# A change to a kernel

A Trainium2 kernel in raw Bass. Each change is traced through the code before it is run; then its result is given, and at the end why.

## The inputs

From the reference program:

~~~python
D_MODEL = 1024
BATCH = 1
SEQ = 512
DEPTH = 1
D_FF = 2816
ROPE_THETA = 10000.0
NORM_EPS = 1e-6
Q_BLOCK = 128
H_A = 8
Q_LORA = 384
KV_LORA = 256
D_NOPE = 64
D_ROPE_A = 32
D_V_A = 64
H_IDX = 8
D_IDX = 32
TOPK_MAX = 256
DIL_PAIRS = ((128, 1), (512, 4), (2048, 16))
N_GROUPS_B = 3
H_B = 4
D_HEAD_B = 64
N_MOD = 9
COLS = (Q_LORA, KV_LORA, D_ROPE_A, D_IDX, H_IDX, 3 * N_GROUPS_B * H_B * D_HEAD_B, 2 * D_MODEL)
D_IN = sum(COLS)
WIDTH_A = H_A * D_V_A
WIDTH_B = H_B * D_HEAD_B
D_MIX = D_MODEL
EPS = 1e-6
MLA_HEADS = 8
MLA_QK_NOPE = 64
MLA_QK_ROPE = 32
MLA_QK_DIM = MLA_QK_NOPE + MLA_QK_ROPE
MLA_V_DIM = 64
MLA_Q_RANK = 256
MLA_KV_RANK = 128
MLA_WIDTH = MLA_HEADS * MLA_V_DIM
ATTN_BLOCK = 128
RET_HEADS = 8
RET_HEAD_DIM = 64
RET_WIDTH = RET_HEADS * RET_HEAD_DIM
RET_CHUNK = 128
IN_SPLITS = (
    MLA_Q_RANK,
    MLA_KV_RANK,
    MLA_QK_ROPE,
    RET_WIDTH, RET_WIDTH, RET_WIDTH, RET_WIDTH,
)
IN_COLS = sum(IN_SPLITS)
PEER_HEADS = 8
PEER_N_KEYS = 128
def setup_inputs(seed=0):
    out = dict(first_inputs(seed))
    for name, value in second_inputs(seed + 1).items():
        if name != "x":
            out[name + "_2"] = value
    return out
def setup_inputs(seed=0):
    import zlib
    import numpy as np
    out = dict(_drawn_inputs(seed))
    spreads = {}
    factors = {'g_pre_ffn2': 2.712,
     'g_post_ffn2': 3.287,
     'g_q_norm_2': 8.0,
     'g_kv_norm_2': 5.061,
     'g_ret_norm_2': 18.271,
     'g_final_2': 7.821,
     'g_norm2_2': 5.245}
    for name, (base, spread) in spreads.items():
        noise = np.random.default_rng([zlib.crc32(name.encode()), seed]).standard_normal(out[name].shape)
        drawn = base * np.exp(spread * noise) if base else spread * noise
        out[name] = __import__('jax').numpy.asarray(drawn.astype(out[name].dtype))
    for name, factor in factors.items():
        out[name] = (out[name] * factor).astype(out[name].dtype)
    return out
~~~

## The kernel

This version passes the check below. Parts that the changes do not touch are left out, as marked.

~~~python
from contextlib import ExitStack
import numpy as np
import concourse.bass as bass
from concourse import mybir
F32 = mybir.dt.float32
F32R = mybir.dt.float32r
I32 = mybir.dt.int32
U32 = mybir.dt.uint32
ALU = mybir.AluOpType
ACT = mybir.ActivationFunctionType
AX = mybir.AxisListType
P = 128
S = 512
D = 1024
TT = S // P
# ... lines 16 to 22 left out
QL, KVL, NOPE, ROPE_A, DV = 384, 256, 64, 32, 64
HEADS = 8
IDX = 32
# ... lines 26 to 34 left out
DQ = NOPE + ROPE_A
# ... lines 36 to 57 left out
        at = sum(x.shape[1] for x in parts)
# ... lines 59 to 95 left out
        self.eng, self.sem, self.n = eng, sem, 0
# ... lines 97 to 102 left out
    nc.scalar.activation(stat, stat, ACT.Sqrt, scale=1.0 / n, bias=b.const("eps")).then_inc(rooted, 1)
class Bufs:
    def __init__(self, nc):
        self.nc, self.sems = nc, []
    def sem(self, name):
        self.sems.append(self.nc.alloc_semaphore(name))
        return self.sems[-1]
    def split_pair(self, own, name, chunks):
        return [own.enter_context(self.nc.sbuf_tensor(f"{name}_{part}", [P, chunks, S], F32R)) for part in ("hi", "lo")]
# ... lines 112 to 115 left out
def mm(nc, out, lhsT, rhs, start, stop):
    return nc.tensor.matmul(out, lhsT, rhs, start=start, stop=stop, skip_group_check=True)
def warm_up(nc, b, n):
    for _ in range(n):
        mm(nc, b.ps[:, 7, :], b.const("identity"), b.const("decay_mask"), True, True)
# ... lines 121 to 128 left out
        self.before, self.dmas_before = 0, 0
# ... lines 130 to 138 left out
        for at, k, src in srcs:
            w = src.shape[-1]
            sp.dma_start(self.raw[:, j, at:at + k * w].rearrange("p (k n) -> p k n", k=k), src).then_inc(self.arrived[j], 16)
    def round(self, act, n, j, dmas, width=SLOT, first=False):
# ... lines 143 to 146 left out
    def rest(self, dve, n, j, width=SLOT):
# ... lines 148 to 173 left out
            def _(sp):
                sp.dma_start(pos_i[0:TT, :], d["positions"].rearrange("a (i p) -> (a i) p", p=P)).then_inc(pos_in, 16)
                sp.dma_start(pos_i[TT:2 * TT, :],
                             d["positions_2"].rearrange("a (i p) -> (a i) p", p=P)).then_inc(pos_in, 16)
                sp.dma_start(b.consts[:, :], d["const_pack"][:, 0:CONSTS["keys"][0]]).then_inc(const_in, 16)
                prefetch(sp, range(0, 1))
                sp.wait_ge(vec_in, 16 * n_vec_dma)
                prefetch(sp, range(1, EARLY_SLOTS))
# ... lines 182 to 200 left out
            def _(pe):
                pe.wait_ge(const_in, 16)
                pe.wait_ge(pos_float, 1)
                ident = b.const("identity")
                nc.tensor.transpose(b.ps[:, 0, 0:2 * TT], pos_rows[:, :], ident[0:2 * TT, 0:2 * TT]).then_inc(cols_up, 1)
                pe.wait_ge(vec_in, 16 * n_vec_dma)
                nc.tensor.transpose(b.ps[:, 1, 0:NVEC], vec_rows[:, :], ident[0:NVEC, 0:NVEC]).then_inc(cols_up, 1)
                nc.tensor.transpose(b.ps[:, 2, 0:NMOD], bias_rows[:, :], ident[0:NMOD, 0:NMOD]).then_inc(cols_up, 1)
# ... lines 209 to 239 left out
MOD_W = 512
# ... lines 241 to 244 left out
def add_chunk(nc, b, dve, w, acc, c_at, part, before, terms=DC):
# ... lines 246 to 255 left out
        ins = mm(nc, ps[:, bass.ds(col + q, 1)], acc[:, q * P:(q + 1) * P], b.const("ones")[:, 0:1], True, True)
# ... lines 257 to 263 left out
    src, at = (d["w_mod"], n) if n < EARLY_1 else (d["w_ada_2"], n - EARLY_1)
# ... lines 265 to 270 left out
    N = EARLY_1 + EARLY_2
    with ExitStack() as own:
        acc = own.enter_context(nc.sbuf_tensor("mod_acc", [P, 2, MOD_W], F32))
        part = b.sem("mod_part")
# ... lines 275 to 279 left out
            def _(sp):
                sp.dma_start(b.x[:, :, :], d["x"].rearrange("a (i p) n -> p (a i) n", p=P)).then_inc(x_in, 16)
                for n in range(NSLOT, N):
                    sp.wait_ge(summed, n - NSLOT + 1)
                    load_early(sp, d, w, w_in, n)
                sp.wait_ge(x_in, 16)
# ... lines 286 to 301 left out
            def _(pe):
                for n in range(N):
                    pe.wait_ge(w_in[n % NSLOT], 16 * (n // NSLOT + 1))
                    for q in range(MOD_COLS):
                        for k in range(ON_DVE, DC):
                            c = (0 if n < EARLY_1 else DC) + k
                            mm(nc, b.ps[:, 1, n * MOD_COLS + q:n * MOD_COLS + q + 1],
                               w[:, n % NSLOT, k, q * P:(q + 1) * P], b.silu_c[:, c:c + 1], k == ON_DVE, k == DC - 1)
                    pe.wait_ge(part, (n + 1) * ON_DVE)
                    sum_columns(nc, b, acc[:, n % 2, :], b.ps[:, 0, :], n * MOD_COLS).then_inc(summed, 1)
# ... lines 312 to 315 left out
        flat = b.rows[:, :, :].rearrange("p a n -> p (a n)").rearrange("p (k n) -> p k n", n=MOD_W)
# ... lines 317 to 319 left out
        self.part = b.sem("late_part")
        self.summed = b.sem("late_summed")
        self.out = b.sem("late_out")
    def load(self, sp, block, c, j, at, first=False):
# ... lines 324 to 327 left out
    def add(self, dve, block, c, j, pair, first=False):
# ... lines 329 to 339 left out
        for block, lo, hi, at in ((0, 0, LATE_1, EARLY_1 * MOD_COLS),
                                  (1, LATE_1, LATE_1 + LATE_2, NMOD1 + EARLY_2 * MOD_COLS)):
# ... lines 342 to 347 left out
    N = LATE_1 + LATE_2
# ... lines 349 to 380 left out
            def _(pe):
                for c in (N - 2, N - 1):
                    late.sums(pe, c, c % 2)
                for n in range(12):
                    pe.wait_ge(diag_ready, n + 1)
                    if n >= 2:
                        pe.wait_ge(row_out, n - 1)
                    mm(nc, b.ps[:, 1 + n % 2, :], b.const("ones"), diag[:, n % 2, :, :].rearrange("p a c -> p (a c)"),
                       True, True).then_inc(row_up, 1)
            @block.scalar
            def _(act):
                for n in range(12):
                    act.wait_ge(row_up, n + 1)
                    nc.scalar.activation(b.rows[:, n // 2, (n % 2) * 512:(n % 2) * 512 + 512], b.ps[:, 1 + n % 2, :],
                                         ACT.Copy).then_inc(row_out, 1)
# ... lines 396 to 418 left out
            def _(sp):
                for n in range(2):
                    load(sp, n)
# ... lines 422 to 511 left out
        def _(sp):
            for m in range(2):
                job_slot(ws, sp, next_jobs, m)
        @block.scalar
        def _(act):
            for src, hi, _lo in chunks:
                nc.scalar.activation(hi, src, ACT.Copy).then_inc(hi_done, 1)
            for m in range(2):
                job_round(ws, act, next_jobs, m)
        @block.vector
        def _(dve):
            for n, (src, hi, lo) in enumerate(chunks):
                dve.wait_ge(hi_done, n + 1)
                nc.vector.tensor_tensor(lo, src, hi, ALU.subtract)
            for m in range(2):
                job_rest(ws, dve, next_jobs, m)
def gate_up_slot(ws, sp, n, j, wg, wu, at, first=False):
    cols = bass.ds(at, P)
    ws.load(sp, n, j, [(0, DC, wg[:, :, cols]), (DC * P, DC, wu[:, :, cols])], first)
def stage_swiglu(nc, b, tag, wg, wu, w_down, h_hi, h_lo, ws, late=None):
# ... lines 532 to 562 left out
                    def beside(at, j, first=False):
                        if late:
                            late.load(sp, part, at + c0, j, (at + (EARLY_2 if part else EARLY_1)) * MOD_W, first)
# ... lines 566 to 704 left out
        ws = WeightStream(nc, b, own, tag, own.enter_context(nc.sbuf_tensor(f"{tag}_w_raw", [P, 2, SLOT], F32)))
        wg = w_gate.rearrange("a (k p) n -> p (a k) n", p=P)
        wu = w_up.rearrange("a (k p) n -> p (a k) n", p=P)
        ws.first = [(32, SLOT)] * 2
# ... lines 709 to 714 left out
class ProjectWeights:
# ... lines 716 to 722 left out
    def load(self, sp, n):
        src, nk = self.sources[n]
        sp.dma_start(self.w[:, n % 2, 0:nk, 0:src.shape[-1]],
                     src.rearrange("(k p) n -> p k n", p=P)).then_inc(self.w_in[n % 2], 16)
def stage_project(nc, b, tag, jobs, weights, ropes=(), copies=(), beside=None):
    slots, w, w_in = 2, weights.w, weights.w_in
    with ExitStack() as own:
        tmp = own.enter_context(nc.sbuf_tensor(f"{tag}_tmp", [P, 4, 256], F32))
        multiplied = b.sem(f"{tag}_multiplied")
        def rope(dve, q):
            n, x1, x2, cos, sin, _d = ropes[q]
# ... lines 734 to 750 left out
        with nc.Block() as block:
            @block.sync
            def _(sp):
                for n in range(slots, len(jobs)):
                    sp.wait_ge(up, (n - slots + 1) * TT)
                    weights.load(sp, n)
            @block.tensor
            def _(pe):
                for n, (src, nk, lhsT, _s) in enumerate(jobs):
                    width = src.shape[-1]
# ... lines 761 to 770 left out
            def _(act):
                for n, (src, _n, _l, stores) in enumerate(jobs):
                    for i in acts:
                        act.wait_ge(up, n * TT + i + 1)
                        for dst, ps in stores(i, b.ps[:, (n % 2) * TT + i, 0:src.shape[-1]]):
                            ins = nc.scalar.activation(dst, ps, ACT.Copy)
                        ins.then_inc(out_act, 1)
# ... lines 778 to 796 left out
                def _(pool):
                    for dst, src in copies:
                        nc.gpsimd.tensor_copy(dst, src)
def job_slot(ws, sp, jobs, m):
    HALF = DC // 2
    src = jobs[m // 2][0].rearrange("(k p) n -> p k n", p=P)
# ... lines 803 to 811 left out
        ws = WeightStream(nc, b, inner, tag, inner.enter_context(nc.sbuf_tensor(f"{tag}_w_raw", [P, 2, SLOT], F32)))
        jobs = jobs_of(h)
        ws.first = [(16, DC // 2 * jobs[0][0].shape[-1])] * 2
        stage_norm_turn(nc, b, f"{tag}_nt", scale_at, shift_at, *h, prefetch=(ws, lambda sp, n: job_slot(ws, sp, jobs, n)),
                        post_row=post_row)
        stage_project_split(nc, b, tag, jobs, ws, ropes=ropes, norms=norms, norms_after=norms_after)
def stage_project_split(nc, b, tag, jobs, ws, add_row=None, ropes=(), norms=(), norms_after=0):
    HALF = DC // 2
    with ExitStack() as own:
# ... lines 821 to 824 left out
        stat = own.enter_context(nc.sbuf_tensor(f"{tag}_stat", [P, max(1, len(norms)), TT], F32))
# ... lines 826 to 829 left out
        inverted = b.sem(f"{tag}_inverted")
        n_slots = 2 * len(jobs)
        width = [job[0].shape[-1] for job in jobs]
# ... lines 833 to 837 left out
        def rope(dve, q):
# ... lines 839 to 851 left out
            nc.vector.tensor_tensor(x2, tmp(2), tmp(3), ALU.add).then_inc(rotated, 1)
# ... lines 853 to 855 left out
        def norm_roots(act):
            act.wait_ge(out_act, 2 * (norms_after + 1))
            act.wait_ge(out_dve, 2 * (norms_after + 1))
            for n, (t, w) in enumerate(norms):
                for i in range(TT):
                    if n:
                        act.wait_ge(squares, (n - 1) * TT + i + 1)
                    nc.scalar.activation(b.tok[:, i, 512:512 + w], t(i), ACT.Square,
                                         accum_out=stat[:, n, i:i + 1]).then_inc(squares, 1)
            for n, (t, w) in enumerate(norms):
                root_mean(nc, b, act, stat[:, n, :], w, squares, TT * len(norms), rooted)
        def norm_scale(dve):
            for n, (t, w) in enumerate(norms):
                dve.wait_ge(rooted, n + 1)
                nc.vector.reciprocal(stat[:, n, :], stat[:, n, :]).then_inc(inverted, 1)
                dve.wait_ge(inverted, n + 1)
# ... lines 872 to 887 left out
            def _(sp):
                for m in range(first, n_slots):
                    job_slot(ws, sp, jobs, m)
            @block.scalar
            def _(act):
                for m in range(n_slots + 2):
                    if first <= m < n_slots:
                        job_round(ws, act, jobs, m)
                    if m >= 2 and m % 2 == 0 and add_row is None:
                        evacuate(act, m // 2 - 1, (0, 2), lambda dst, ps: nc.scalar.activation(dst, ps, ACT.Copy), out_act)
                    if norms and m == 2 * norms_after + 3:
                        norm_roots(act)
# ... lines 900 to 919 left out
                def _(pool):
                    for n in range(len(jobs)):
                        at = slice(n * 512, (n + 1) * 512)
                        for i in range(TT):
                            pool.wait_ge(out_dve, n * TT + i + 1)
                            nc.gpsimd.tensor_tensor(b.x[:, i, at], b.x[:, i, at], b.tok[:, i, at], ALU.add)
# ... lines 926 to 942 left out
def stage_turn(nc, b, tag, jobs, prefetch=None):
# ... lines 944 to 947 left out
    with nc.Block() as block:
        if prefetch:
            @block.sync
            def _(sp):
                prefetch(sp)
        @block.tensor
        def _(pe):
            ident = b.const("identity")
            for n, (src, f, _d, _s) in enumerate(jobs):
                if n >= NB:
                    pe.wait_ge(out_act if n % 2 == 0 else out_dve, (n - NB) // 2 + 1)
                for i in range(TT):
                    ins = nc.tensor.transpose(b.ps[0:f, n % NB, i * P:(i + 1) * P], src(i), ident)
                ins.then_inc(turned, 1)
        @block.scalar
        def _(act):
            for n, (_src, f, dst, scale) in enumerate(jobs):
                if n % 2 == 0:
                    act.wait_ge(turned, n + 1)
                    nc.scalar.activation(dst, b.ps[0:f, n % NB, :], ACT.Copy,
                                         scale=1.0 if scale is None else scale).then_inc(out_act, 1)
        @block.vector
        def _(dve):
            for n, (_src, f, dst, scale) in enumerate(jobs):
                if n % 2:
                    dve.wait_ge(turned, n + 1)
                    if scale is None:
                        ins = nc.vector.tensor_copy(dst, b.ps[0:f, n % NB, :])
# ... lines 976 to 1083 stand in the diff
    with ExitStack() as own:
        neg = own.enter_context(nc.sbuf_tensor(f"{tag}_neg", [P, 2, width], F32))
        prob = own.enter_context(nc.sbuf_tensor(f"{tag}_prob", [P, 4, width], F32))
        prob_t = own.enter_context(nc.sbuf_tensor(f"{tag}_prob_t", [P, 4, width], F32))
        neg_max = own.enter_context(nc.sbuf_tensor(f"{tag}_neg_max", [P, N], F32))
        total = own.enter_context(nc.sbuf_tensor(f"{tag}_total", [P, N], F32))
        inverse = own.enter_context(nc.sbuf_tensor(f"{tag}_inverse", [P, N], F32))
        scores_up = b.sem(f"{tag}_pair_scores_up")
        biased = b.sem(f"{tag}_biased")
        exp_done = b.sem(f"{tag}_exp_done")
        inverted = b.sem(f"{tag}_inverted")
        scaled = b.sem(f"{tag}_scaled")
        prob_up = b.sem(f"{tag}_prob_turned")
        prob_out = b.sem(f"{tag}_prob_t_out")
        values_up = b.sem(f"{tag}_pair_values_up")
        value_out = b.sem(f"{tag}_value_out")
        flat = b.ps[:, :, :].rearrange("p k n -> p (k n)")
        size = [bias.shape[-1] for _p, bias, _v, _d in items]
        def turn_ps(n):
            return flat[:, 2048:2048 + size[n]]
        def score_ps(n):
            return flat[:, (n % 2) * 1024:(n % 2) * 1024 + size[n]]
        def value_ps(n):
            at = DV * (n % 2)
            return b.ps[at:at + DV, 6 + n % 2, 0:P]
        with nc.Block() as block:
            @block.tensor
            def _(pe):
                ident = b.const("identity")
                def scores(p):
                    if p >= 1:
                        pe.wait_ge(biased, 2 * p)
                    for one, two in zip(items[2 * p][0], items[2 * p + 1][0]):
                        for n, (col, cols, lhsT, rhs) in ((2 * p, one), (2 * p + 1, two)):
                            ins = mm(nc, score_ps(n)[:, col:col + cols], lhsT, rhs, True, True)
                    ins.then_inc(scores_up, 1)
                def turn(n):
                    pe.wait_ge(scaled, n + 1)
                    if n >= 1:
                        pe.wait_ge(prob_out, n)
                    for k in range(size[n] // P):
                        ins = nc.tensor.transpose(turn_ps(n)[:, k * P:(k + 1) * P], prob[:, n % 4, k * P:(k + 1) * P], ident)
                    ins.then_inc(prob_up, 1)
                def values(p):
                    pe.wait_ge(prob_out, 2 * p + 2)
                    if p >= 1:
                        pe.wait_ge(value_out, 2 * p)
                    for k in range(size[2 * p] // P):
                        for n in (2 * p, 2 * p + 1):
                            ins = mm(nc, value_ps(n), items[n][2][k], prob_t[:, n % 4, k * P:(k + 1) * P], k == 0,
                                     k == size[n] // P - 1)
                    ins.then_inc(values_up, 1)
                for p in range(NP + 2):
                    if p < NP:
                        scores(p)
                    if 0 <= p - 1 < NP:
                        turn(2 * p - 2)
                    if p >= 2:
                        values(p - 2)
                    if 0 <= p - 1 < NP:
                        turn(2 * p - 1)
            @block.vector
            def _(dve):
                if bias_in:
                    dve.wait_ge(bias_in, 16)
                for p in range(NP + 1):
                    for n in (2 * p, 2 * p + 1):
                        if p < NP:
                            dve.wait_ge(scores_up, p + 1)
                            if n >= 2:
                                dve.wait_ge(exp_done, n - 1)
                            nc.vector.tensor_tensor_reduce(neg[:, n % 2, 0:size[n]], score_ps(n), items[n][1], -scale, 3e38,
                                                           ALU.add, ALU.min, neg_max[:, n:n + 1]).then_inc(biased, 1)
                    if p >= 1:
                        n = 2 * p - 2
                        dve.wait_ge(prob_up, n + 1)
                        if p >= 3:
                            dve.wait_ge(values_up, p - 2)
                        nc.vector.tensor_copy(prob_t[:, n % 4, 0:size[n]], turn_ps(n)).then_inc(prob_out, 1)
                    for n in (2 * p, 2 * p + 1):
                        if p < NP:
                            dve.wait_ge(exp_done, n + 1)
                            nc.vector.reciprocal(inverse[:, n:n + 1], total[:, n:n + 1]).then_inc(inverted, 1)
                            dve.wait_ge(inverted, n + 1)
# ... lines 1168 to 1172 left out
            def _(act):
                for p in range(NP + 2):
                    for n in (2 * p, 2 * p + 1):
                        if p < NP:
                            act.wait_ge(biased, n + 1)
                            if n >= 4:
                                act.wait_ge(prob_up, n - 3)
                            nc.scalar.activation(prob[:, n % 4, 0:size[n]], neg[:, n % 2, 0:size[n]], ACT.Exp, bias=neg_max[:, n:n + 1],
                                                 scale=-1.0, accum_out=total[:, n:n + 1]).then_inc(exp_done, 1)
                    if 0 <= p - 1 < NP:
                        n = 2 * p - 1
                        act.wait_ge(prob_up, n + 1)
                        if p >= 3:
                            act.wait_ge(values_up, p - 2)
                        nc.scalar.activation(prob_t[:, n % 4, 0:size[n]], turn_ps(n), ACT.Copy).then_inc(prob_out, 1)
                    if p >= 2:
                        for n in (2 * p - 4, 2 * p - 3):
                            act.wait_ge(values_up, p - 1)
                            nc.scalar.activation(items[n][3], value_ps(n), ACT.Copy).then_inc(value_out, 1)
def stage_index_scores(nc, b, q_idx_t, k_idx_t, w_idx, score):
    FILL = -1e37
    items = [(i, h) for i in range(1, TT) for h in range(HEADS)]
    with ExitStack() as own:
# ... lines 1196 to 1199 left out
        with nc.Block() as block:
            @block.tensor
            def _(pe):
                for n, (i, h) in enumerate(items):
                    if n >= 4:
                        pe.wait_ge(relu_done, n - 3)
                    at = 32 * (h % 4)
                    mm(nc, b.ps[:, n % 4, 0:(i + 1) * P], q_idx_t[at:at + 32, h // 4, i * P:(i + 1) * P],
                       k_idx_t[at:at + 32, 0:(i + 1) * P], True, True).then_inc(up, 1)
            @block.scalar
            def _(act):
                for n, (i, h) in enumerate(items):
                    act.wait_ge(up, n + 1)
                    if n >= 2:
                        act.wait_ge(added, n - 1)
                    nc.scalar.activation(relu[:, n % 2, 0:(i + 1) * P], b.ps[:, n % 4, 0:(i + 1) * P], ACT.Relu,
                                         scale=(IDX * HEADS) ** -0.5).then_inc(relu_done, 1)
            @block.vector
            def _(dve):
# ... lines 1219 to 1229 left out
                dve.wait_ge(added, len(items))
# ... lines 1231 to 1233 left out
class Selection:
    def __init__(self, nc, b, own, score):
        self.nc, self.score, self.done = nc, score, 0
        self.best = own.enter_context(nc.sbuf_tensor("idx_best", [P, 2, 8], F32))
        self.link = Chain(None, b.sem("select_chain"))
    def rounds(self, dve, count):
# ... lines 1240 to 1243 left out
        for _ in range(min(count, (TT - 1) * EACH - self.done)):
# ... lines 1245 to 1251 left out
def stage_gated_up(nc, b, d, parts, h, o_a, o_b, z, ws, next_jobs):
# ... lines 1253 to 1256 left out
    with ExitStack() as own:
# ... lines 1258 to 1261 left out
        part = b.tok[:, 2:4, :].rearrange("p j (g n) -> p j g n", g=2)
# ... lines 1263 to 1267 left out
        with nc.Block() as block:
# ... lines 1269 to 1302 left out
            def _(act):
                for src, hi, _lo in chunks:
                    nc.scalar.activation(hi, src, ACT.Copy).then_inc(split_hi, 1)
# ... lines 1306 to 1308 left out
                for m in range(DC):
# ... lines 1310 to 1321 left out
                    nc.scalar.activation(z[0][:, m, :], part[:, j, 0, :], ACT.Copy).then_inc(z_hi_done, 1)
                job_round(ws, act, next_jobs, 1)
            @block.vector
            def _(dve):
                for n, (src, hi, lo) in enumerate(chunks):
                    dve.wait_ge(split_hi, n + 1)
                    nc.vector.tensor_tensor(lo, src, hi, ALU.subtract).then_inc(split_lo, 1)
# ... lines 1329 to 1346 left out
            def _(pool):
                for m in range(DC):
                    z_m = part[:, m % 2, 0, :]
                    pool.wait_ge(read, 2 * (m + 1))
                    nc.gpsimd.tensor_tensor(z_m, z_m, part[:, m % 2, 1, :], ALU.add).then_inc(z_sum, 1)
                    pool.wait_ge(z_sum, m + 1)
                    pool.wait_ge(z_hi_done, m + 1)
                    nc.gpsimd.tensor_tensor(z[1][:, m, :], z_m, z[0][:, m, :], ALU.subtract).then_inc(z_done, 1)
# ... lines 1355 to 1364 left out
        score_up = b.sem("ret_score_up")
# ... lines 1366 to 1373 left out
        inverted = b.sem("ret_inverted")
# ... lines 1375 to 1378 left out
        def score_ps(j, half):
            return b.ps[:, 2 * (j % 2) + half, 0:S - j * P]
        with nc.Block() as block:
            @block.sync
            def _(sp):
                at = CONSTS["head_mean"][0]
                sp.dma_start(heads[:, :], const_pack[:, at:at + 2 * P]).then_inc(heads_in, 16)
            @block.tensor
            def _(pe):
                def scores(p, tiles):
                    for j in tiles:
                        for half in range(2):
                            n = p * 2 * TT + 2 * j + half
                            at = DH * half
                            if n >= 4:
                                pe.wait_ge(masked, n - 3)
                            mm(nc, score_ps(j, half), k_t[at:at + DH, p, j * P:(j + 1) * P], q_t[at:at + DH, p, j * P:S],
                               True, True).then_inc(score_up, 1)
                def values(p):
                    pe.wait_ge(masked, (p + 1) * 2 * TT)
                    if p >= 2:
                        pe.wait_ge(normed, p - 1)
                    for j in range(TT):
                        for half in range(2):
                            h, at = 2 * p + half, DH * half
                            ins = mm(nc, b.ps[at:at + DH, 4 + p % 2, j * P:S], v[:, j, h * DH:(h + 1) * DH],
                                     kept[:, p % 2, half, j, 0:S - j * P], j == 0, j == TT - 1)
                    ins.then_inc(y_up, 1)
# ... lines 1407 to 1493 left out
def stage_peer(nc, b, d, h, out):
# ... lines 1495 to 1533 left out
    feat = b.feat[:, :, :].rearrange("p a n -> p (a n)")
# ... lines 1535 to 1559 left out
    with ExitStack() as own:
        def sb(name, shape, dt=F32):
            return own.enter_context(nc.sbuf_tensor(name, shape, dt))
# ... lines 1563 to 1615 left out
        exp_done = b.sem("peer_exp_done")
# ... lines 1617 to 1649 left out
        with nc.Block() as block:
# ... lines 1651 to 1765 left out
            def _(dve):
# ... lines 1767 to 1943 left out
                for i in range(ND):
# ... lines 1945 to 1947 left out
                    nc.vector.tensor_tensor(b.x[:, i, :], b.x[:, i, :], b.tok[:, i, :], ALU.add).then_inc(added, 1)
# ... lines 1949 to 1952 left out
            def _(act):
                def u_round(n):
# ... lines 1955 to 1959 left out
                    nc.scalar.activation(u_hi[:, n % 2, :, :].rearrange("p k c -> p (k c)"),
                                         u_raw[:, n // 2 % 2, n % 2, :, :].rearrange("p k c -> p (k c)"),
                                         ACT.Copy).then_inc(u_hi_done, 1)
                def v_round(m):
# ... lines 1964 to 1966 left out
                    nc.scalar.activation(v_hi[:, m % 2, :], v_raw[m // 2 % 2][:, m % 2, :], ACT.Copy).then_inc(v_hi_done, 1)
                def w_round(m):
# ... lines 1969 to 1971 left out
                    nc.scalar.activation(w_hi[:, m % 2, :], slots[(KEPT + m) % NS], ACT.Copy).then_inc(w_hi_done, 1)
# ... lines 1973 to 1979 left out
                def q_cols(g):
# ... lines 1981 to 1983 left out
                    nc.scalar.activation(q_ring[:, g % 4, :], b.ps[:, 6 + g % 2, :], ACT.Copy).then_inc(q_out, 1)
                def score_cols(g):
                    act.wait_ge(s_up, g + 1)
                    nc.scalar.activation(s[:, :, g, :], b.ps[:, g % 2, :].rearrange("p (i k) -> p i k", i=TT),
                                         ACT.Copy).then_inc(s_out, 1)
                def list_cols(i):
                    act.wait_ge(list_up, i + 1)
                    nc.scalar.activation(lists_t[:, i, :, :].rearrange("p a t -> p (a t)"), b.ps[:, 4, 0:3 * P],
                                         ACT.Copy).then_inc(list_out, 1)
                def exps(i):
                    act.wait_ge(routed, whole_at[i])
                    nc.scalar.activation(lists[:, i % 2, 2, :], lists[:, i % 2, 2, :], ACT.Exp).then_inc(exp_done, 1)
                def gate_cols(n):
# ... lines 1997 to 2004 left out
                    nc.scalar.activation(dst, b.ps[:, gate_banks[n % 4], :].rearrange("p (t k) -> p t k", t=BATCH),
                                         ACT.Copy).then_inc(gate_out, 1)
                    if q == PER_CHUNK - 1:
# ... lines 2008 to 2012 left out
                        nc.scalar.activation(near, stage[c % 2][:, KEPT:KEPT + QUAD, :], ACT.Copy).then_inc(gate_near, 1)
                u_round(0)
                u_round(1)
                nc.scalar.activation(iota_ps, b.const("iota"), ACT.Copy).then_inc(keys_up, 1)
                act.wait_ge(sub_up, 1)
                nc.scalar.activation(sub_keys_t.rearrange("p g k -> p (g k)"), b.ps[:, 5, 0:2 * P],
                                     ACT.Copy).then_inc(sub_out, 1)
# ... lines 2020 to 2026 left out
                nc.scalar.activation(keys_ps, keys[:, :], ACT.Copy).then_inc(keys_up, 1)
# ... lines 2028 to 2050 left out
                def square(n, i):
                    act.wait_ge(added, n + 1)
                    nc.scalar.activation(feat[:, i * D:(i + 1) * D], b.x[:, i, :], ACT.Square,
                                         accum_out=b.stat[:, i:i + 1]).then_inc(squares, 1)
                    act.wait_ge(squares, n + 1)
                    nc.scalar.activation(b.stat[:, i:i + 1], b.stat[:, i:i + 1], ACT.Sqrt, scale=1.0 / D,
                                         bias=b.const("eps")).then_inc(rooted, 1)
# ... lines 2058 to 2075 left out
            def _(pe):
                ident = b.const("identity")
# ... lines 2078 to 2111 left out
                def sums_of(m):
# ... lines 2113 to 2115 left out
                    for i in range(ND):
                        tok = slice(i * P, (i + 1) * P)
# ... lines 2118 to 2175 left out
def cols3(t, i, c0, heads, width):
    return t[:, i, c0:c0 + heads * width].rearrange("p (h c) -> p h c", c=width)
def job_ropes(b, n, t, c0, heads, pos, decay=None, width=DH, at=0, half=DH // 2, table=ROPE_A // 2):
    out = []
    for i in range(TT):
        v = cols3(t, i, c0, heads, width)
        cos = b.cos[:, pos * TT + i, table:table + half].unsqueeze(1).to_broadcast([P, heads, half])
        sin = b.sin[:, pos * TT + i, table:table + half].unsqueeze(1).to_broadcast([P, heads, half])
        factors = decay and (v, b.const(decay)[:, i * HEADS:(i + 1) * HEADS].unsqueeze(2).to_broadcast([P, HEADS, DH]))
        out.append((n, v[:, :, at:at + half], v[:, :, at + half:at + 2 * half], cos, sin, factors))
    return out
def shared_ropes(b, n, t, c0, pos):
    half = ROPE_A // 2
    at = slice(pos * TT, (pos + 1) * TT)
    return [(n, t[:, :, c0:c0 + half], t[:, :, c0 + half:c0 + 2 * half], b.cos[:, at, 0:half], b.sin[:, at, 0:half], None)]
def mixer_one(nc, b, d):
    w_in = d["w_in"].rearrange("a k n -> (a k) n")
    HQ = GRP * HB
    with ExitStack() as mix:
        latents = mix.enter_context(ExitStack())
        lat = latents.enter_context(nc.sbuf_tensor("latents", [P, TT, C_QKV], F32))
        oa_t = b.tok[:, 0:2, :].rearrange("p a (c n) -> p (a c) n", n=S)
        score = b.tok[:, 0:2, :].rearrange("p a (c n) -> p (a c) n", n=S)
        selection = Selection(nc, b, latents, score)
        ob_t = b.tok[:, 2, :].rearrange("p (c n) -> p c n", n=S)
        with ExitStack() as dil:
            qk = dil.enter_context(nc.sbuf_tensor("dil_qk", [P, TT, 2 * HQ * DH], F32))
            v = dil.enter_context(nc.sbuf_tensor("dil_v", [P, TT, HQ * DH], F32))
            def jobs_of(h):
                def plain(k, i):
                    return h[0][:, k, i * P:(i + 1) * P], h[1][:, k, i * P:(i + 1) * P]
                def strided(k, r):
                    return h[0][:, k, r:S:TT], h[1][:, k, r:S:TT]
                jobs = []
                for n in range(3):
                    at = C_QKV + 512 * n
                    jobs.append((w_in[:, at:at + 512], plain,
                                 lambda i, ps, n=n: [(qk[:, i, 512 * n:512 * n + 512], ps)]))
                for at, w in ((0, 512), (512, C_QKV - 512)):
                    jobs.append((w_in[:, at:at + w], plain, lambda i, ps, at=at, w=w: [(lat[:, i, at:at + w], ps)]))
# ... lines 2216 to 2227 left out
            with ExitStack() as att:
                qk_t = att.enter_context(nc.sbuf_tensor("dil_qk_t", [P, HQ, S], F32))
                bias = att.enter_context(nc.sbuf_tensor("dil_bias", [P, TT, S + 2 * P], F32))
                bias_in = b.sem("dil_bias_in")
                with ExitStack() as index:
# ... lines 2233 to 2239 left out
                    def load_first(sp):
                        weights.load_first(sp)
                        sp.dma_start(bias[:, :, :], d["dilated_bias"].rearrange("p (r n) -> p r n", r=TT)).then_inc(bias_in, 16)
# ... lines 2243 to 2256 left out
                items = []
# ... lines 2258 to 2275 left out
        with ExitStack() as dsa:
            q_t = dsa.enter_context(nc.sbuf_tensor("dsa_q_t", [DQ, HEADS, S], F32))
            k_t = dsa.enter_context(nc.sbuf_tensor("dsa_k_t", [DQ, HEADS, S], F32))
            v = dsa.enter_context(nc.sbuf_tensor("dsa_v", [P, TT, HEADS * DV], F32))
            with ExitStack() as prep:
# ... lines 2281 to 2298 left out
                jobs.append((w_uk, 2, from_kv,
                             lambda i, ps: [(cols3(kk, i, 0, HEADS, DQ)[:, :, 0:NOPE],
                                             ps.rearrange("p (h c) -> p h c", c=NOPE))]))
                jobs.append((w_uv, 2, from_kv, lambda i, ps: [(v[:, i, :], ps)]))
                ropes = []
                for n in range(2):
                    ropes += job_ropes(b, n, q, 384 * n, 384 // DQ, 0, None, DQ, NOPE, ROPE_A // 2, 0)
                copies = [(cols3(kk, i, 0, HEADS, DQ)[:, :, NOPE:DQ],
                           lat[:, i, C_KR:C_KR + ROPE_A].unsqueeze(1).to_broadcast([P, HEADS, ROPE_A])) for i in range(TT)]
                stage_project(nc, b, "uq1", jobs, weights, ropes, copies, lambda dve, n: selection.rounds(dve, (4, 4, 5, 3, 0)[n + 1]))
                jobs = []
                for src, dst in ((q, q_t), (kk, k_t)):
# ... lines 2311 to 2319 stand in the diff
        ws.before, ws.dmas_before, ws.first = 2 * DC, 32 * DC, True
        jobs = output_jobs(b, d["w_o"].rearrange("a k n -> (a k) n"), z)
        with ExitStack() as gated:
            h = b.split_pair(gated, "gated_h", DC)
            o_a = b.split_pair(gated, "branch_a", 4)
# ... lines 2325 to 2343 stand in the diff
            w = (i + 1) * P
# ... lines 2345 to 2351 stand in the diff
        y_t = b.tok[:, :, :].rearrange("p i (a n) -> p (i a) n", n=S)
        lat = mix.enter_context(nc.sbuf_tensor("latents2", [P, TT, C2_RET], F32))
        with ExitStack() as heads:
            rq = heads.enter_context(nc.sbuf_tensor("ret_q", [P, TT, RW], F32))
            rk = heads.enter_context(nc.sbuf_tensor("ret_k", [P, TT, RW], F32))
            rv = heads.enter_context(nc.sbuf_tensor("ret_v", [P, TT, RW], F32))
            rg = heads.enter_context(nc.sbuf_tensor("ret_g", [P, TT, RW], F32))
            def jobs_of(h):
                def plain(k, i):
                    return h[0][:, k, i * P:(i + 1) * P], h[1][:, k, i * P:(i + 1) * P]
                jobs = []
                for n, t in enumerate((rq, rk, rv, rg)):
                    at = C2_RET + n * RW
                    jobs.append((w_in[:, at:at + RW], plain, lambda i, ps, t=t: [(t[:, i, :], ps)]))
# ... lines 2366 to 2371 left out
            with ExitStack() as ret:
                q_t = ret.enter_context(nc.sbuf_tensor("ret_q_t", [P, 4, S], F32))
                k_t = ret.enter_context(nc.sbuf_tensor("ret_k_t", [P, 4, S], F32))
# ... lines 2375 to 2379 left out
        with ExitStack() as mla:
            q_t = mla.enter_context(nc.sbuf_tensor("mla_q_t", [DQ, HEADS, S], F32))
            k_t = mla.enter_context(nc.sbuf_tensor("mla_k_t", [DQ, HEADS, S], F32))
            v = mla.enter_context(nc.sbuf_tensor("mla_v", [P, TT, HEADS * DV], F32))
            with ExitStack() as prep:
# ... lines 2385 to 2410 left out
                for n in range(2):
                    ropes += job_ropes(b, n, q, 384 * n, 384 // DQ, 1, None, DQ, NOPE, ROPE_A // 2, 0)
                copies = [(cols3(kk, i, 0, HEADS, DQ)[:, :, NOPE:DQ],
                           lat[:, i, C2_KR:C2_KR + ROPE_A].unsqueeze(1).to_broadcast([P, HEADS, ROPE_A]))
# ... lines 2415 to 2417 left out
                for src, dst in ((q, q_t), (kk, k_t)):
                    jobs += [(lambda i, h=h, src=src: src[:, i, h * DQ:(h + 1) * DQ], DQ, dst[:, h, :], None)
                             for h in range(HEADS)]
                stage_turn(nc, b, "mlaqk", jobs)
            with ExitStack() as att:
                bias = att.enter_context(nc.sbuf_tensor("mla_bias", [P, S + P], F32))
                with nc.Block() as block:
                    @block.vector
                    def _(dve):
                        nc.vector.memset(bias[:, 0:S - P], 0.0)
                        nc.vector.tensor_copy(bias[:, S - P:S], b.const("causal_bias"))
                latent_pairs(nc, b, "mla", q_t, k_t, v, lambda i: bias[:, S - (i + 1) * P:S], y_t[:, 0:4, :])
        y = b.split_pair(mix, "y", DC)
        ws = WeightStream(nc, b, mix, "o2", b.feat_slots)
        ws.first = True
        jobs = output_jobs(b, d["w_out_2"].rearrange("a k n -> (a k) n"), y)
        stage_split(nc, b, "y_split", [(y_t, *y)], ws, jobs)
        stage_project_split(nc, b, "o2", jobs, ws, add_row=3)
def peer(nc, b, d, out):
    with ExitStack() as own:
        h = b.split_pair(own, "query_h", DC)
        stage_norm_turn(nc, b, "nt5", 4, 12, *h, keep_tokens=b.tok[:, TT - 1, :])
        stage_peer(nc, b, d, h, out)
def build_program(nc, d, out, upto=99):
    b = Bufs(nc)
    b.n_freq = ROPE_A // 2 + DH // 2
    with ExitStack() as ctx:
        def sb(name, shape, dt=F32):
            return ctx.enter_context(nc.sbuf_tensor(name, shape, dt))
        b.consts = sb("consts", [P, CONSTS["keys"][0]])
        b.x = sb("residual", [P, TT, D])
        b.tok = sb("tok", [P, TT, D])
        b.feat = sb("feat", [P, DC, S])
# ... lines 2451 to 2460 left out
        b.ps = ctx.enter_context(nc.psum_tensor("ps", [P, 8, 512], F32))
        def const(name):
            at, n = CONSTS[name]
            return b.consts[:, at:at + n]
        b.const = const
# ... lines 2466 to 2514 left out
~~~

## The check

Each version is built for the chip and then run in the instruction-level simulator with its race detector on. The run must end, and the outputs must be finite and agree with the reference within bounds. A version can fail by a data race, a semaphore race, a deadlock, NaN or inf, wrong values, a read of memory that it has not written, or a refusal by the build. The simulator fills memory that was never written with NaN and refuses most reads of bytes that still belong to an earlier tile.

## Change 1, to the kernel above

~~~diff
--- before.py
+++ after.py
@@ -976,108 +976,6 @@
                     else:
                         ins = nc.vector.tensor_scalar(dst, b.ps[0:f, n % NB, :], scale, None, ALU.mult)
                     ins.then_inc(out_dve, 1)
-def stage_attention(nc, b, tag, items, width, scale, beside=None):
-    N = len(items)
-    with ExitStack() as own:
-        neg = own.enter_context(nc.sbuf_tensor(f"{tag}_neg", [P, 2, width], F32))
-        prob = own.enter_context(nc.sbuf_tensor(f"{tag}_prob", [P, 2, width], F32))
-        prob_t = own.enter_context(nc.sbuf_tensor(f"{tag}_prob_t", [P, 2, width], F32))
-        neg_max = own.enter_context(nc.sbuf_tensor(f"{tag}_neg_max", [P, N], F32))
-        total = own.enter_context(nc.sbuf_tensor(f"{tag}_total", [P, N], F32))
-        inverse = own.enter_context(nc.sbuf_tensor(f"{tag}_inverse", [P, N], F32))
-        score_up = b.sem(f"{tag}_score_up")
-        biased = b.sem(f"{tag}_biased")
-        exp_done = b.sem(f"{tag}_exp_done")
-        prob_up = b.sem(f"{tag}_prob_turned")
-        prob_out = b.sem(f"{tag}_prob_t_out")
-        inverted = b.sem(f"{tag}_inverted")
-        value_up = b.sem(f"{tag}_value_up")
-        value_out = b.sem(f"{tag}_value_out")
-        flat = b.ps[:, :, :].rearrange("p k n -> p (k n)")
-        def score_ps(n):
-            return flat[:, (n % 2) * 1024:(n % 2) * 1024 + 1024]
-        turn_ps = flat[:, 2048:3072]
-        def value_ps(n):
-            return b.ps[:, 6 + n % 2, 0:DV]
-        with nc.Block() as block:
-            @block.tensor
-            def _(pe):
-                ident = b.const("identity")
-                def scores(n):
-                    if n >= 2:
-                        pe.wait_ge(biased, n - 1)
-                    for col, lhsT, rhs in items[n][0]:
-                        ins = mm(nc, score_ps(n)[:, col:col + rhs.shape[-1]], lhsT, rhs, True, True)
-                    ins.then_inc(score_up, 1)
-                def turn(n):
-                    pe.wait_ge(exp_done, n + 1)
-                    if n >= 1:
-                        pe.wait_ge(prob_out, n)
-                    for k in range(items[n][2] // P):
-                        ins = nc.tensor.transpose(turn_ps[:, k * P:(k + 1) * P], prob[:, n % 2, k * P:(k + 1) * P], ident)
-                    ins.then_inc(prob_up, 1)
-                def values(n):
-                    pe.wait_ge(prob_out, n + 1)
-                    if n >= 2:
-                        pe.wait_ge(value_out, n - 1)
-                    rhs = items[n][3]
-                    for k in range(len(rhs)):
-                        ins = mm(nc, value_ps(n), prob_t[:, n % 2, k * P:(k + 1) * P], rhs[k], k == 0, k == len(rhs) - 1)
-                    ins.then_inc(value_up, 1)
-                for n in range(N + 2):
-                    if n == 1 and not beside:
-                        warm_up(nc, b, 8)
-                    if n < N:
-                        scores(n)
-                    if 0 <= n - 1 < N:
-                        turn(n - 1)
-                    if 0 <= n - 2:
-                        values(n - 2)
-            @block.vector
-            def _(dve):
-                for n in range(N + 1):
-                    if n < N:
-                        _p, bias, w, _v, _d = items[n]
-                        dve.wait_ge(score_up, n + 1)
-                        if n >= 2:
-                            dve.wait_ge(exp_done, n - 1)
-                        nc.vector.tensor_tensor_reduce(neg[:, n % 2, 0:w], score_ps(n)[:, 0:w], bias, -scale, 3e38,
-                                                       ALU.add, ALU.min, neg_max[:, n:n + 1]).then_inc(biased, 1)
-                        if beside:
-                            beside(dve, n)
-                    if n >= 1:
-                        m = n - 1
-                        dve.wait_ge(exp_done, m + 1)
-                        nc.vector.reciprocal(inverse[:, m:m + 1], total[:, m:m + 1]).then_inc(inverted, 1)
-                        if m % 2 == 0:
-                            w = items[m][2]
-                            dve.wait_ge(prob_up, m + 1)
-                            if m >= 2:
-                                dve.wait_ge(value_up, m - 1)
-                            nc.vector.tensor_copy(prob_t[:, m % 2, 0:w], turn_ps[:, 0:w]).then_inc(prob_out, 1)
-            @block.scalar
-            def _(act):
-                for n in range(N + 2):
-                    if n < N:
-                        w = items[n][2]
-                        act.wait_ge(biased, n + 1)
-                        if n >= 2:
-                            act.wait_ge(prob_up, n - 1)
-                        nc.scalar.activation(prob[:, n % 2, 0:w], neg[:, n % 2, 0:w], ACT.Exp, bias=neg_max[:, n:n + 1],
-                                             scale=-1.0, accum_out=total[:, n:n + 1]).then_inc(exp_done, 1)
-                    m = n - 1
-                    if 0 <= m < N and m % 2 == 1:
-                        w = items[m][2]
-                        act.wait_ge(prob_up, m + 1)
-                        if m >= 2:
-                            act.wait_ge(value_up, m - 1)
-                        nc.scalar.activation(prob_t[:, m % 2, 0:w], turn_ps[:, 0:w], ACT.Copy).then_inc(prob_out, 1)
-                    m = n - 2
-                    if m >= 0:
-                        act.wait_ge(value_up, m + 1)
-                        act.wait_ge(inverted, m + 1)
-                        nc.scalar.activation(items[m][4], value_ps(m), ACT.Copy,
-                                             scale=inverse[:, m:m + 1]).then_inc(value_out, 1)
 def stage_attention_pairs(nc, b, tag, items, width, scale, bias_in=None, beside=None):
     N = len(items)
     NP = N // 2
@@ -2311,9 +2209,9 @@
                     jobs += [(lambda i, h=h, src=src: src[:, i, h * DQ:(h + 1) * DQ], DQ, dst[:, h, :], None)
                              for h in range(HEADS)]
                 stage_turn(nc, b, "dsaqk", jobs)
-            latent_attention(nc, b, "dsa", q_t, k_t, v,
-                             lambda i: score[:, i, 0:(i + 1) * P] if i else b.const("causal_bias"), oa_t,
-                             lambda dve, n: selection.rounds(dve, 1 if n % 4 < 3 else 0))
+            latent_pairs(nc, b, "dsa", q_t, k_t, v,
+                         lambda i: score[:, i, 0:(i + 1) * P] if i else b.const("causal_bias"), oa_t,
+                         lambda dve, p: selection.rounds(dve, 1))
         latents.close()
         z = b.split_pair(mix, "z", DC)
         ws = WeightStream(nc, b, mix, "gated", b.feat_slots)
@@ -2325,19 +2223,7 @@
             o_b = b.split_pair(gated, "branch_b", 2)
             stage_gated_up(nc, b, d, [(b.feat, *h), (oa_t, *o_a), (ob_t, *o_b)], h, o_a, o_b, z, ws, jobs)
         stage_project_split(nc, b, "o1", jobs, ws)
-def latent_attention(nc, b, tag, q_t, k_t, v, bias, o_t, beside=None):
-    with ExitStack() as own:
-        o = own.enter_context(nc.sbuf_tensor(f"{tag}_o", [P, TT, HEADS * DV], F32))
-        items = []
-        for i in range(TT):
-            for h in range(HEADS):
-                w = (i + 1) * P
-                items.append(([(0, q_t[:, h, i * P:w], k_t[:, h, 0:w])], bias(i), w,
-                              [v[:, k, h * DV:(h + 1) * DV] for k in range(i + 1)], o[:, i, h * DV:(h + 1) * DV]))
-        stage_attention(nc, b, tag, items, S, DQ ** -0.5, beside)
-        stage_turn(nc, b, f"{tag}o", [(lambda i, n=n: o[:, i, n * P:(n + 1) * P], P, o_t[:, n, :], None)
-                                      for n in range(4)])
-def latent_pairs(nc, b, tag, q_t, k_t, v, bias, o_t):
+def latent_pairs(nc, b, tag, q_t, k_t, v, bias, o_t, beside=None):
     items = []
     for i in range(TT):
         for h in range(HEADS):
@@ -2345,7 +2231,7 @@
             at = DV * (h % 2)
             items.append(([(0, w, q_t[:, h, i * P:w], k_t[:, h, 0:w])], bias(i),
                           [v[:, k, h * DV:(h + 1) * DV] for k in range(i + 1)], o_t[at:at + DV, h // 2, i * P:w]))
-    stage_attention_pairs(nc, b, tag, items, S, DQ ** -0.5)
+    stage_attention_pairs(nc, b, tag, items, S, DQ ** -0.5, beside=beside)
 def mixer_two(nc, b, d):
     w_in = d["w_in_2"].rearrange("a k n -> (a k) n")
     with ExitStack() as mix:
~~~

### Trace

1. The diff, hunk by hunk.
   - Hunk 1 deletes `stage_attention` with its own buffers, semaphores, `turn_ps` and `warm_up` call.
   - Hunk 2 makes the dsa part of `mixer_one` call `latent_pairs` instead of `latent_attention`, with destination `oa_t`, bias from `score`, and `beside` equal to `selection.rounds(dve, 1)` per pair.
   - Hunk 3 deletes `latent_attention`, including buffer `dsa_o` and the closing `stage_turn` into `o_t`. It also gives `latent_pairs` a `beside` argument.
   - Hunk 4 forwards `beside=beside` to `stage_attention_pairs`.

2. Hunk 1: does any printed caller of `stage_attention` remain? The only printed call stood inside `latent_attention`, deleted in hunk 3, and the only printed call of that was the dsa one. `mixer_two` already uses `latent_pairs`. Both names go together. The semaphores of the deleted stage were waited on only inside it, so no outside wait is stranded.

3. Operands on the new path. `q_t` and `k_t` are [96, 8, 512], and `v` is [128, 4, 512], the same shapes as in the mla call. `items` holds 32 entries, so NP = 16, and h pairs (0,1), (2,3) and so on share i, hence `size[2p] == size[2p+1]`. The widest `size` is 512, so `score_ps` uses bank 0 or bank 2, `turn_ps` bank 4, and `value_ps` banks 6 and 7 at partitions 0:64 and 64:128. The destination `o_t[at:at + DV, h // 2, i * P:w]` starts at partition 0 or 64, matching the PSUM start. Nothing illegal shows here.

4. Space. The old stage held `neg`, `prob` and `prob_t` at 2×512 fp32 each (12 KiB) plus `dsa_o` at 8 KiB. The new one holds 2+4+4 rows of 512 fp32, which is 20 KiB, and no `dsa_o`. dummy

5. Where does the output now land? The two aliases are
   `oa_t = b.tok[:, 0:2, :].rearrange("p a (c n) -> p (a c) n", n=S)` and
   `score = b.tok[:, 0:2, :].rearrange("p a (c n) -> p (a c) n", n=S)`.
   They are the same bytes with the same indexing. In the old form, values went to `dsa_o`, and `oa_t` was written only by `stage_turn`, after the attention block had ended and `score` was dead. In the new form, ScalarE writes `oa_t` inside the block in which VectorE still reads `score`.

6. Do the indices really meet? The write of item n = 8i+h goes to chunk h//2, columns 128i to 128(i+1).
   - Item 0: partitions 0:64, chunk 0, columns 0:128. Bias for i = 0 is `causal_bias`, so score chunk 0 is not read. Harmless.
   - Item 2 (i=0, h=2): partitions 0:64, chunk 1, columns 0:128.
   - Item 3: partitions 64:128, the same columns.
   - Items 4 and 5: chunk 2, columns 0:128. Items 6 and 7: chunk 3, columns 0:128.
   Bias of items 8 to 15 is `score[:, 1, 0:256]`, of 16 to 23 `score[:, 2, 0:384]`, and of 24 to 31 `score[:, 3, 0:512]`. So the outputs of items 2 to 7 fall on scores not yet consumed.

7. Is the write of item 2 ordered against the bias read of item 8? ScalarE at p = 3 runs the Exp of items 6 and 7, then the `prob_t` copy of n = 5, then waits `values_up >= 2` and writes items 2 and 3, giving `value_out` 3 and 4.
   VectorE at p = 4, n = 8 waits `scores_up >= 5` and `exp_done >= 7`. The Exp of item 6 is `exp_done` 7, and it comes before the write of item 2 on ScalarE, so that wait does not cover the write. The n = 9 read waits `exp_done >= 8`, from the Exp of item 7, also before it.
   Could `scores_up` 5 carry the order? TensorE's `scores(4)` waits `biased >= 8` only. Before it, at p = 3, `values(1)` waited `value_out >= 2`, which covers items 0 and 1. `value_out >= 4` is waited on by `values(2)`, issued at p = 4 after `scores(4)`. So it does not.
   Could earlier VectorE waits carry it? At p = 3 VectorE waits `prob_up >= 5`, `values_up >= 1` and `exp_done >= 8`. `prob_up` 5 is `turn(4)`, at TensorE p = 3 before `values(1)`. None of these follows `value_out` 3.
   The opposite direction is open too: the ScalarE write waits on `values_up` 2, whose chain reaches `prob_out` 4 and VectorE at p = 2, before n = 8 is read.
   Printed waits therefore leave `score[0:64, 1, 0:128]` written by ScalarE and read by VectorE with no order. The Trainium skill says the engines run in parallel and synchronise only through semaphores, so queue position on one orders nothing on the other.

8. Does something later restore order? The n = 10 read waits `exp_done >= 9`, whose Exp is issued after the item 2 write on ScalarE. That read follows the write in issue, and takes attention outputs where scores should be. At n = 16 the same holds for chunk 2. So even a benign timing gives wrong bias values.

9. The selection path. `beside` is called in lines left out (1168 to 1172 are among them), and `rounds` is only partly printed. `Selection` keeps `self.score` and works on it from VectorE, so a round on chunk 2 or 3 beside ScalarE's writes of items 4 to 7 would be a second conflict of the same kind. The exact tile of each round is not printed.

10. The number of rounds. The old call asked for one round for three of every four items: 24 over the block and 18 before item 24. The new one would ask for 16, and 12 before p = 12, if called once per pair. The total needed is `(TT - 1) * EACH` and EACH is not printed, so a shortfall stays possible and unproved. It would give wrong values, not an earlier stop.

11. Deadlock check. `biased`, `prob_out`, `values_up` and `value_out` keep the protocol with N = 32 that mla also uses. First trip: `scores(0)`, then biased 1 and 2, Exp, `scaled`, turn, values. Last: `values(15)` waits `prob_out >= 32`, reached by VectorE at p = 16 for n = 30 and ScalarE at p = 16 for n = 31. No cycle shows in the printed lines.

12. Weighing. The unordered pair of step 7 is a structural lack of a semaphore edge, present on every schedule, and is met around pair 4 of the dsa attention. The wrong values of step 8 are compared only at the end of the run. The race detector is expected to report ScalarE's write of `oa_t` against VectorE's access to `score` first, either for the bias read or for a selection round. The forecast is a data race.

Verdict before the run: it fails with a data race (chance of passing: 3 in 100).

### Result

The version failed with a data race.

~~~text
RaceCondition: Single-core race (core 0)
READ(tok) without proper synchronization with prior op WRITE(tok) which is Activation instruction #305, but this READ is only synchronized with Activation instructions through #303.
Prior Instruction I-5916 : ACT Activation wait:S[dsa_pair_values_up]>=2 out=[dt.float32@tok_set+512:[[4096, 64], [1, 128]]] in=[dt.float32@ps_set+3072:[[4096, 64], [1, 128]], 0, 1, 0] func=ActivationFunctionType.Copy  update:S[dsa_value_out]++1
Current Instruction I-5643 : DVE TENSOR_TENSOR_REDUCE_ADD_MIN wait:S[dsa_exp_done]>=7 out=[dt.float32@dsa_neg_set:[[1024, 128], [1, 256]], dt.float32@dsa_neg_max_set+8:[[32, 128], [1, 1]]] in=[dt.float32@ps_set:[[4096, 128], [1, 256]], dt.float32@tok_set+512:[[4096, 128], [1, 256]], 300000000000000000000000000000000000000, -0.10206207261596575] isa_opcode=174 verify=True op_name=TENSOR_TENSOR_REDUCE_ADD_MIN rd1_en=True subdim=0 shape=CustomDveShape.TTSS imm2=0.0 row=1 perf_max=0 stateful=False 
~~~

## Trying a fix

Step 7 found it: `wait:S[dsa_pair_values_up]>=2` writing `tok_set+512` on 64 partitions is item 2; the read with `dsa_exp_done>=7` and `dsa_neg_max_set+8` is item 8's bias. A separate destination also removes step 9's conflict; two rounds per pair close step 10's possible shortfall.

~~~diff
--- before.py
+++ after.py
@@ -2210,7 +2210,12 @@
                              for h in range(HEADS)]
                 stage_turn(nc, b, "dsaqk", jobs)
+            o_t = dsa.enter_context(nc.sbuf_tensor("dsa_o_t", [P, 4, S], F32))
             latent_pairs(nc, b, "dsa", q_t, k_t, v,
-                         lambda i: score[:, i, 0:(i + 1) * P] if i else b.const("causal_bias"), oa_t,
-                         lambda dve, p: selection.rounds(dve, 1))
+                         lambda i: score[:, i, 0:(i + 1) * P] if i else b.const("causal_bias"), o_t,
+                         lambda dve, p: selection.rounds(dve, 2))
+            with nc.Block() as block:
+                @block.vector
+                def _(dve):
+                    nc.vector.tensor_copy(oa_t, o_t[:, :, :])
         latents.close()
         z = b.split_pair(mix, "z", DC)
~~~

ScalarE now writes `dsa_o_t`, and `oa_t` is filled in a later block, when `score` is dead. The buffer adds 8 KiB; the dilated phase appears to hold more, so space should suffice. If `beside` runs once per pair, 16 rounds are asked for before item 16 and 24 before item 24, against 12 and 18 before the change. The remaining risk is the left-out `beside` lines and an unordered last selection write before a bias read. Chance of passing: 83 in 100.

The patched version passed the check.

The run confirms that `dsa_o_t` fits and that the race is gone; the patched version was not run on a chip. The patch cures the fault. It gives up the direct write to `oa_t`, bringing back an 8 KiB buffer and adding a copy block. `selection.rounds(dve, 2)` guesses at the left-out `EACH` and `beside` lines; no run tested it alone, so a shortfall at one round is not proven. The printed mla call keeps its bias outside `y_t`.

## Why change 1 failed

The deciding rule, that engines synchronise only through semaphores, is in the Trainium skill's architecture page. Before the change the scores were protected by placement: outputs went to `dsa_o`, and `stage_turn` wrote `oa_t` only after the attention block. A chip is harmed too: the code orders item 10's bias read behind item 2's write, so it takes outputs for scores whatever the timing (not run).

The trace in hindsight. Step 7 decided it, and step 5 supplied the alias; both hold. Step 9 rested on left-out lines of `Selection`; the result does not show whether a round collides as well. Step 10's doubt about too few rounds stays open, because the patched version asks for two per pair. Step 11's finding of no cycle is supported by the pass with the same semaphores. Step 8's overwritten bias is absent from the patched version.

To carry over. When a change drops a staging buffer and writes results straight to their destination, list every view of that destination's memory and check that each remaining access that needs the old contents comes before the new write. Where another engine makes that access, a semaphore wait, the end of a block or another all-engine barrier has to give the order.
